# Neighborhood and differential attention block with a product-key expert retrieval layer

A Trainium2 kernel in raw Bass, and a series of changes to it. Each change is traced through the code, then its result is given.

The kernel first runs a fixed list of matmul groups over eight PSUM banks: the tensor engine fills `bank[g % BANKS]`, and the scalar or vector engine evacuates it, counted by `pe_group`, `act_evac` and `dve_evac`. In the second phase the vector engine picks 16 experts for each of 32 heads (4 tiles of 8) in `choose`, and the Pool queue gathers their rows into `downs` and `ups`. The vector engine forms dot products with `u_cur`, the scalar engine turns them into gate terms and diagonal matrices, and the tensor engine sums the weighted `ups` rows into banks 0 and 1. `take_sums` copies those banks to `sums`, counted by `sum_read`, and the vector engine adds the residual and normalises. Most vector instructions that depend on each other are ordered by `dve_step`, whose expected value is carried through the loops as `base`.

## The inputs

The reference program's inputs, by name, type and shape:

~~~text
x: float32 [1, 512, 1024]
c: float32 [1, 1024]
w_ada: float32 [1, 1024, 6144]
b_ada: float32 [1, 6144]
w_in: float32 [1, 1024, 3072]
w_out: float32 [1, 1024, 1024]
na_rpb: float32 [1, 8, 15, 31]
t5_bias: float32 [32, 4]
lambda_q1: float32 [1, 64]
lambda_k1: float32 [1, 64]
lambda_q2: float32 [1, 64]
lambda_k2: float32 [1, 64]
diff_subln: float32 [1, 128]
ln1_g: float32 [1, 1024]
ln1_b: float32 [1, 1024]
w_query: float32 [1, 1024, 2048]
sub_keys: float32 [1, 2, 128, 128]
expert_down: float32 [1, 16384, 1024]
expert_up: float32 [1, 16384, 1024]
ln2_g: float32 [1, 1024]
ln2_b: float32 [1, 1024]
~~~

## The kernel

This version passes the check below. Parts that the changes do not touch are left out, as marked.

~~~python
import math
from contextlib import ExitStack
import numpy as np
import concourse.bass as bass
from concourse import mybir
F32 = mybir.dt.float32
U32 = mybir.dt.uint32
ALU = mybir.AluOpType
ACT = mybir.ActivationFunctionType
AX_X = mybir.AxisListType.X
P = 128
D = 1024
SEQ = 512
TILES = SEQ // P
KB = D // P
HALF = 512
GRID_W = 64
GRID_H = SEQ // GRID_W
NA_HEADS, DH = 8, 64
WIN_ROWS, WIN_COLS = 8, 16
RPB_R, RPB_C = 2 * WIN_ROWS - 1, 2 * WIN_COLS - 1
DIFF_HEADS = 4
T5_BUCKETS, T5_MAX_DIST = 32, 128
PEER_HEADS, NKEYS, TOPK = 8, 128, 16
LN_EPS = 1e-5
ALPHA = 2.0 ** 0.25
LAMBDA_INIT = 0.8 - 0.6 * math.exp(-0.0)
NEG_BIG = -1e30
REMOVED = -3.4e38
T5_SPAN = SEQ + 3 * P
BANKS = 8
WSLOTS = 5
ADA_CHUNKS, IN_CHUNKS = 12, 6
ADA_FIRST = 4
STREAM = [("ada", i) for i in range(ADA_FIRST)]
# ... lines 36 to 38 left out
CHUNKS = len(STREAM)
ATT = [(t, h) for t in range(TILES) for h in range(NA_HEADS + DIFF_HEADS)]
NA_BIAS_SLOT = [0, 1]
T5_SLOT = 2
OUT_SLOT = [3, 4]
QUERY_SLOT = [0, 1, 2, 3]
DOWN_SLOTS, UP_SLOTS = 8, 16
HEADS = TILES * PEER_HEADS
LAG = 4
def maps_of(a):
    return 1 if ATT[a][1] < NA_HEADS else 2
# ... lines 50 to 72 left out
GROUPS = phase_a_groups()
INDEX = {g: i for i, g in enumerate(GROUPS)}
ON_DVE = ("ada", "scores", "values", "out")
def evacuated(g):
    on_dve = GROUPS[g][0] in ON_DVE
    return on_dve, sum((GROUPS[i][0] in ON_DVE) == on_dve for i in range(g + 1))
LAST_PROJ = INDEX[("proj", (STREAM.index(("proj", IN_CHUNKS - 1)), IN_CHUNKS - 1, 3))]
LAST_ADA = INDEX[("ada", (CHUNKS - 1, ADA_CHUNKS - 1, 0))]
EVAC = [evacuated(g) for g in range(len(GROUPS))]
MAPS_BEFORE = [sum(maps_of(b) for b in range(a)) for a in range(len(ATT) + 1)]
DIFFS_BEFORE = [sum(maps_of(b) == 2 for b in range(a)) for a in range(len(ATT) + 1)]
def build(nc, x, c, w_ada, b_ada, w_in, w_out, na_rpb, t5_bias, lambda_q1, lambda_k1, lambda_q2,
# ... lines 85 to 87 left out
    with ctx:
        def sb(name, shape, dt=F32):
            return ctx.enter_context(nc.sbuf_tensor(name, shape, dt))
        def sem(name):
            return ctx.enter_context(nc.semaphore(name))
# ... lines 93 to 129 left out
        ups = region_qw[:, region_q:region_q + UP_SLOTS * D].rearrange("p (r d) -> p r d", d=D)
        zeros = region_qw[:, 4096:4096 + HALF]
        diag = region_qw[:, 4608:5120].rearrange("p (r m) -> p r m", r=4)
        gate_arg = region_qw[:, 7168:7680]
# ... lines 134 to 142 left out
        probs_t = misc[:, 3072:4096].rearrange("p (r k s) -> p r k s", r=2, k=4)
        head_scores = misc[:, 2048:2304].rearrange("p (a n) -> p a n", a=2)
        top_v = misc[:, 2304:2336].rearrange("p (a k) -> p a k", a=2)
        top_i = misc[:, 2336:2368].bitcast(U32).rearrange("p (a k) -> p a k", a=2)
        best_v = misc[:, 2368:2384]
        top_if = misc[:, 2560:2592].rearrange("p (a k) -> p a k", a=2)
# ... lines 149 to 176 left out
        bank = [ctx.enter_context(nc.psum_tensor(f"bank{i}", [P, HALF], F32)) for i in range(BANKS)]
        na_scr = nc.dram_tensor("na_scr", [GRID_W * NA_HEADS * RPB_R * GRID_W], F32, kind="Internal")
        t5_scr = nc.dram_tensor("t5_scr", [DIFF_HEADS * P * (D + 1)], F32, kind="Internal")
# ... lines 180 to 199 left out
        lam_exp = sem("lam_exp")
        dve_step = sem("dve_step")
        pool_step = sem("pool_step")
        var_ready = sem("var_ready")
        rstd_ready = sem("rstd_ready")
        h_ready = sem("h_ready")
        exp_done = sem("exp_done")
        diff_done = sem("diff_done")
        mixed_ready = sem("mixed_ready")
        u_ready = sem("u_ready")
        max_ready = sem("max_ready")
        ada_summed = sem("ada_summed")
        idx_ready = sem("idx_ready")
        pool_paced = sem("pool_paced")
        dve_paced = sem("dve_paced")
        act_paced = sem("act_paced")
        down_idx_copied = sem("down_idx_copied")
        up_idx_copied = sem("up_idx_copied")
        down_in = [sem(f"down_in{i}") for i in range(DOWN_SLOTS)]
        up_in = [sem(f"up_in{i}") for i in range(UP_SLOTS)]
        down_free = sem("down_free")
        up_free = sem("up_free")
        dots_done = sem("dots_done")
        act_done = sem("act_done")
        weight_done = sem("weight_done")
        weight_copied = sem("weight_copied")
        diag_done = sem("diag_done")
        slot_summed = sem("slot_summed")
        zero_set = sem("zero_set")
        tile_summed = sem("tile_summed")
        sum_read = sem("sum_read")
        sums_free = sem("sums_free")
        var2_ready = sem("var2_ready")
# ... lines 233 to 240 left out
        def _(sp):
            sp.dma_start(x_sb[:, :, :], x[0].rearrange("(t p) d -> p t d", p=P)).then_inc(x_in, 16)
            sp.dma_start(c_col, c.rearrange("a (k p) -> p (a k)", p=P), allow_slow_non_contiguous=True).then_inc(tables_in, 16)
            sp.dma_start(na_place_sb, na_place).then_inc(tables_in, 16)
            sp.dma_start(t5_place_sb, t5_place).then_inc(tables_in, 16)
            sp.dma_start(t5_lhs, t5_bias).then_inc(tables_in, 16)
            sp.dma_start(keys_nat, sub_keys[0].rearrange("a n k -> n a k")).then_inc(tables_in, 16)
            sp.wait_ge(ones_set, 1)
            sp.dma_start(rpb_t[0:RPB_C, :], na_rpb[0].rearrange("h r c -> c (h r)"), allow_slow_non_contiguous=True).then_inc(rpb_in, 16)
            for i, v in enumerate((lambda_q1, lambda_k1, lambda_q2, lambda_k2)):
                sp.dma_start(lam_in[:, i, :], v[0].partition_broadcast(P)).then_inc(rows_in, 16)
# ... lines 252 to 254 left out
            def chunk_used(n):
                kind, i = STREAM[n]
                if kind == "ada":
                    sp.wait_ge(ada_summed, i + 1)
                else:
                    sp.wait_ge(pe_group, INDEX[("proj", (n, i, 3))] + 1)
            def load_chunk(n):
                kind, i = STREAM[n]
                src = (w_ada if kind == "ada" else w_in)[0, :, i * HALF:(i + 1) * HALF]
                if n >= WSLOTS:
                    chunk_used(n - WSLOTS)
                sp.dma_start(w_slot[n % WSLOTS], src.rearrange("(k p) n -> p k n", p=P))\
                  .then_inc(w_in_slot[n % WSLOTS], 16)
# ... lines 268 to 282 left out
            def load_na_bias(t):
                for half in range(2):
                    r = 2 * t + half
                    sp.dma_start(w_flat[NA_BIAS_SLOT[t % 2]][64 * half:64 * half + 64, :].rearrange("p (h s) -> p h s", h=NA_HEADS),
                                 bass.AP(na_scr, (WIN_ROWS - 1 - r) * GRID_W,
                                         [[NA_HEADS * RPB_R * GRID_W, GRID_W], [RPB_R * GRID_W, NA_HEADS],
                                          [1, SEQ]])).then_inc(na_bias_in[t % 2], 16)
# ... lines 290 to 326 left out
        def _(pool):
            steps = [0]
            def link(ins):
                steps[0] += 1
                ins.then_inc(pool_step, 1)
                pool.wait_ge(pool_step, steps[0])
            nc.gpsimd.memset(rpb_t, 1.0).then_inc(ones_set, 1)
# ... lines 334 to 336 left out
            nc.gpsimd.iota(iota16[:, :], [[1, TOPK]], base=0, channel_multiplier=0,
                           allow_small_or_imprecise_dtypes=True).then_inc(consts, 1)
            link(nc.gpsimd.memset(neg_half, -0.5))
            n = 0
# ... lines 341 to 346 left out
            def gather_downs(head, k):
                pool.wait_ge(idx_ready, head + 1)
                nc.gpsimd.tensor_copy(cur_idx[:, k, :], expert_idx[:, bass.ds(head * TOPK, TOPK)])\
                  .then_inc(down_idx_copied, 1)
                pool.wait_ge(down_idx_copied, head + 1)
                for j in range(TOPK):
                    if j % 4 == 0:
                        pool.wait_ge(down_free, head * TOPK + j + 4)
                        pool.sem_inc(pool_paced, 1)
                    nc.gpsimd.indirect_dma_start(
                        downs[j % DOWN_SLOTS], None, expert_down[0],
                        bass.IndirectOffsetOnAxis(cur_idx[:, k, j:j + 1], 0)).then_inc(down_in[j % DOWN_SLOTS], 16)
            def gather_ups(head, k):
                nc.gpsimd.tensor_copy(cur_idx[:, 2 + k, :], expert_idx[:, bass.ds(head * TOPK, TOPK)])\
                  .then_inc(up_idx_copied, 1)
                pool.wait_ge(up_idx_copied, head + 1)
                for j in range(TOPK):
                    if j % 4 == 0:
                        pool.wait_ge(up_free, head * TOPK + j + 4)
                        pool.sem_inc(pool_paced, 1)
                    nc.gpsimd.indirect_dma_start(
                        ups[:, j, :], None, expert_up[0],
                        bass.IndirectOffsetOnAxis(cur_idx[:, 2 + k, j:j + 1], 0)).then_inc(up_in[j], 16)
# ... lines 370 to 380 left out
        def _(pe):
            def product(ps, pairs):
                last = None
                for i, (a, b) in enumerate(pairs):
                    last = nc.tensor.matmul(ps, a, b, start=(i == 0), stop=(i == len(pairs) - 1))
                return last
# ... lines 387 to 389 left out
            for g, (kind, args) in enumerate(GROUPS):
                ps = bank[g % BANKS]
                if g >= BANKS:
                    on_dve, count = EVAC[g - BANKS]
                    pe.wait_ge(dve_evac if on_dve else act_evac, count)
                if kind == "na_table":
                    j, = args
# ... lines 397 to 480 left out
                elif kind == "key_scores":
                    t, b = args
                    pe.wait_ge(act_evac, EVAC[INDEX[("query", (t, b))]][1])
                    for i in range(4):
                        last = nc.tensor.matmul(ps[:, i * P:(i + 1) * P], query_t[:, 4 * b + i, :],
                                                keys_t[:, i % 2, :], start=True, stop=True)
                last.then_inc(pe_group, 1)
            pe.wait_ge(pe_group, len(GROUPS))
            pe.sem_inc(up_free, UP_SLOTS)
            pe.wait_ge(zero_set, 1)
            with pe.Fori(0, TILES) as t:
                pe.wait_ge(sum_read, t * 2 + 2)
                for s in range(2):
                    nc.tensor.matmul(bank[s][:, :], zeros[:, 0:P], zeros, start=True, stop=False)
                with pe.Fori(0, PEER_HEADS // 2) as pair:
                    for k in range(2):
                        for j in range(TOPK):
                            at = (t * (PEER_HEADS // 2) + pair) * 2 * TOPK + k * TOPK + j
                            pe.wait_ge(diag_done, at + 1)
                            pe.wait_ge(up_in[j], ((t * (PEER_HEADS // 2) + pair) * 2 + k + 1) * 16)
                            for s in range(2):
                                last = nc.tensor.matmul(bank[s][:, :], diag[:, j % 4, :],
# ... lines 503 to 505 left out
                for s in range(2):
                    last = nc.tensor.matmul(bank[s][:, :], zeros[:, 0:P], zeros, start=False, stop=True)
                last.then_inc(tile_summed, 1)
        @block.scalar
        def _(act):
            act.wait_ge(tables_in, 80)
            nc.scalar.activation(c_exp, c_col, ACT.Exp, scale=-1.0).then_inc(c_exp_done, 1)
            act.wait_ge(lam_sum, 2)
            nc.scalar.activation(lam, lam, ACT.Exp).then_inc(lam_exp, 1)
            for g, (kind, args) in enumerate(GROUPS):
                ps = bank[g % BANKS]
                if kind == "scores":
                    a, m = args
                    slot = (a % 3) * 2 + m
                    act.wait_ge(max_ready, MAPS_BEFORE[a] + m + 1)
                    nc.scalar.activation(probs[:, a % 3, m, :], probs[:, a % 3, m, :], ACT.Exp,
                                         bias=max_neg[:, slot:slot + 1],
                                         accum_out=row_sum[:, slot:slot + 1]).then_inc(exp_done, 1)
                if kind in ON_DVE:
                    continue
                act.wait_ge(pe_group, g + 1)
                scale = 1.0
                if kind == "na_table":
                    j, = args
# ... lines 530 to 537 left out
                elif kind == "h_t":
                    t, s = args
                    if (t, s) == (0, 0):
                        act.wait_ge(t5_written, 16)
                    dst = h_t[:, 4 * s:4 * s + 4, t * P:(t + 1) * P]
                    ps = ps[:, :].rearrange("p (k s) -> p k s", k=4)
                elif kind == "proj":
                    _, which, b = args
                    if (which, b) == (0, 0):
                        act.wait_ge(na_written, 16)
                    if which % 3 == 2:
                        dst = v_sb[:, b, (which // 3) * HALF:(which // 3 + 1) * HALF]
                    else:
                        dst = qk_t[:, (which // 3) * 8 + (which % 3) * 4 + b, :]
                        if which % 3 == 0:
                            scale = DH ** -0.5
                elif kind == "probs_t":
                    a, = args
# ... lines 556 to 559 left out
                elif kind == "u_t":
                    t, s = args
                    dst = u_t[:, 4 * s:4 * s + 4, :].rearrange("p k s -> p (k s)")
                elif kind == "query":
                    t, b = args
                    dst = query_t[:, 4 * b:4 * b + 4, :].rearrange("p k s -> p (k s)")
                elif kind == "key_scores":
                    t, b = args
                    at = t * PEER_HEADS + 2 * b
                    if (t, b) == (0, 0):
                        act.wait_ge(u_ready, TILES)
                    dst = key_scores[:, at:at + 2, :].rearrange("p h n -> p (h n)")
                nc.scalar.activation(dst, ps if kind in ("keys_t", "na_table", "h_t") else ps[:, :], ACT.Copy, scale=scale).then_inc(act_evac, 1)
            def front(head, k):
                act.wait_ge(dots_done, head + 1)
                act.sem_inc(act_paced, 1)
                nc.scalar.activation(gate_exps[:, k, :], gate_arg[:, bass.ds(head * TOPK, TOPK)], ACT.Exp,
                                     accum_out=gate_sum[:, k:k + 1]).then_inc(act_done, 1)
                nc.scalar.activation(acts[:, k, :], dots_all[:, bass.ds(head * TOPK, TOPK)], ACT.Gelu)\
                  .then_inc(act_done, 1)
            def diagonals(head, k):
                act.wait_ge(weight_done, head + 1)
                act.sem_inc(act_paced, 1)
                nc.scalar.activation(slot_w[:, k, :], weights[:, bass.ds(head * TOPK, TOPK)], ACT.Copy)\
                  .then_inc(weight_copied, 1)
                act.wait_ge(weight_copied, head + 1)
                for j in range(TOPK):
                    act.wait_ge(up_free, head * TOPK + j + UP_SLOTS - 4 + 1)
                    nc.scalar.activation(diag[:, j % 4, :], ident[:, :], ACT.Copy,
                                         scale=slot_w[:, k, j:j + 1]).then_inc(diag_done, 1)
            def take_sums(t):
                act.wait_ge(sums_free, t + 1)
                act.wait_ge(tile_summed, t + 1)
                for s in range(2):
                    nc.scalar.activation(sums[:, s * HALF:(s + 1) * HALF], bank[s][:, :], ACT.Copy).then_inc(sum_read, 1)
            def deviation(t):
                act.wait_ge(var2_ready, t + 1)
                nc.scalar.activation(rstd4[:, 0:1], mean_var[:, 1:2], ACT.Sqrt, bias=var4[:, 0:1]).then_inc(sqrt_done, 1)
            def weigh(pair):
                for k in range(2):
                    front(pair * 2 + k, k)
                    diagonals(pair * 2 + k, k)
            nc.scalar.activation(zeros.rearrange("p (a m) -> p a m", a=4), ident[:, :].unsqueeze(1)
                                 .to_broadcast([P, 4, P]), ACT.Copy, scale=0.0).then_inc(zero_set, 1)
            act.sem_inc(sum_read, 2)
            pairs = PEER_HEADS // 2
            weigh(0)
            with act.Fori(0, TILES - 1) as t:
                with act.Fori(1, pairs) as pair:
                    weigh(t * pairs + pair)
                take_sums(t)
                weigh(t * pairs + pairs)
                deviation(t)
            with act.Fori((TILES - 1) * pairs + 1, TILES * pairs) as pair:
                weigh(pair)
            take_sums(TILES - 1)
            deviation(TILES - 1)
        @block.vector
        def _(dve):
            v = nc.vector
            steps = [0]
            norms = [0]
            def link(ins):
                steps[0] += 1
                ins.then_inc(dve_step, 1)
                dve.wait_ge(dve_step, steps[0])
            def statistics(src):
                for s in range(2):
                    last = v.bn_stats(stats[:, s, :], src[:, s * HALF:(s + 1) * HALF])
                link(last)
                link(v.bn_aggr(mean_var, stats[:, :, :]))
            def rsqrt_var(width):
                norms[0] += 1
                dve.wait_ge(rstd_ready, norms[0])
            def normalise(dst, src):
                statistics(src)
                v.tensor_copy(var4[:, 0:1], mean_var[:, 1:2]).then_inc(var_ready, 1)
                rsqrt_var(1)
                link(v.tensor_scalar(dst, src, mean_var[:, 0:1], rstd4[:, 0:1], ALU.subtract, ALU.mult))
            v.memset(ones, 1.0)
            dve.wait_ge(tables_in, 80)
            v.tensor_copy(t5_rep, t5_lhs.unsqueeze(2).to_broadcast([T5_BUCKETS, DIFF_HEADS, P])).then_inc(c_ready, 2)
            dve.wait_ge(c_exp_done, 1)
            link(v.tensor_scalar_add(c_exp, c_exp, 1.0))
# ... lines 644 to 646 left out
            for i in range(2):
                v.tensor_tensor_reduce(out=lam_in[:, 2 * i, :], in0=lam_in[:, 2 * i, :], in1=lam_in[:, 2 * i + 1, :],
                                       scale=1.0, scalar=0.0, op0=ALU.mult, op1=ALU.add,
                                       accum_out=lam[:, i:i + 1]).then_inc(lam_sum, 1)
            dve.wait_ge(lam_exp, 1)
# ... lines 652 to 656 left out
            for g, (kind, args) in enumerate(GROUPS):
                ps = bank[g % BANKS]
                if kind == "ada":
# ... lines 660 to 676 left out
                    part, s = n // 2, n % 2
                    dst = (mods_a[:, part, :] if part < 2 else mods[:, part - 2, :])[:, s * HALF:(s + 1) * HALF]
                    v.scalar_tensor_tensor(out=dst, in0=ps[:, :], scalar=0.0 if part in (0, 3) else 1.0, in1=dst,
                                           op0=ALU.add, op1=ALU.add).then_inc(dve_evac, 1)
                elif kind == "h_t" and args[1] == 0:
# ... lines 682 to 689 left out
                elif kind == "scores":
# ... lines 691 to 697 left out
                    if h < NA_HEADS:
                        bias = w_flat[NA_BIAS_SLOT[t % 2]][:, h * SEQ:(h + 1) * SEQ]
                    else:
                        lo = SEQ - P - t * P
                        bias = t5_bias_sb[:, h - NA_HEADS, lo:lo + SEQ]
                    dve.wait_ge(pe_group, g + 1)
                    v.tensor_tensor_reduce(out=probs[:, a % 3, m, :], in0=ps[:, :], in1=bias, scale=1.0,
                                           scalar=-3.0e38, op0=ALU.add, op1=ALU.max,
                                           accum_out=row_max[:, slot:slot + 1]).then_inc(dve_evac, 1)
                    dve.wait_ge(dve_evac, EVAC[g][1])
                    v.tensor_scalar_mul(max_neg[:, slot:slot + 1], row_max[:, slot:slot + 1], -1.0)\
                     .then_inc(max_ready, 1)
                elif kind == "values":
# ... lines 711 to 713 left out
                    if h < NA_HEADS:
                        slot = (a % 3) * 2
                        v.tensor_scalar(mixed[:, t, h * DH:(h + 1) * DH], ps[:, 0:DH], row_inv[:, slot:slot + 1],
                                        None, ALU.mult).then_inc(dve_evac, 1)
                    else:
                        lo = HALF + (h - NA_HEADS) * P
                        v.tensor_copy(mixed[:, t, lo:lo + P], ps[:, 0:P]).then_inc(dve_evac, 1)
                    if h == NA_HEADS + DIFF_HEADS - 1:
                        dve.wait_ge(dve_evac, EVAC[g][1])
# ... lines 723 to 732 left out
                        link(last)
                        v.tensor_tensor(o4, o4, subln[:, :].unsqueeze(1).to_broadcast([P, DIFF_HEADS, P]),
                                        ALU.mult).then_inc(mixed_ready, 1)
                elif kind == "out":
# ... lines 737 to 752 left out
                        link(v.tensor_tensor(tmp, tmp, mods[:, 2, :], ALU.mult))
                        v.tensor_tensor(u_sb[:, t, :], tmp, mods[:, 1, :], ALU.add).then_inc(u_ready, 1)
                        dve.wait_ge(u_ready, t + 1)
                if kind == "scores" and args[1] == maps_of(args[0]) - 1 and args[0] >= 1:
                    finish_maps(v, dve, link, args[0] - 1, row_inv, row_sum, exp_done, neg_lambda, probs, diff_done)
                if kind == "probs_t" and args[0] == len(ATT) - 2:
                    finish_maps(v, dve, link, len(ATT) - 1, row_inv, row_sum, exp_done, neg_lambda, probs, diff_done)
            local = [0]
            def step(base, ins):
                local[0] += 1
                ins.then_inc(dve_step, 1)
                dve.wait_ge(dve_step, base + local[0])
            def step_alone(base, ins):
                step(base, ins)
                dve.sem_inc(dve_paced, 1)
            def choose_head(base, at):
                local[0] = 0
                step_alone(base, v.tensor_copy(head_scores, key_scores_of(at)))
                for a in range(2):
                    s = head_scores[:, a, :]
                    step_alone(base, v.max(top_v[:, a, 0:8], s))
                    step_alone(base, v.max_index(top_i[:, a, 0:8], top_v[:, a, 0:8], s))
                    step_alone(base, v.match_replace(s, top_v[:, a, 0:8], s, REMOVED))
                    step_alone(base, v.max(top_v[:, a, 8:16], s))
                    step_alone(base, v.max_index(top_i[:, a, 8:16], top_v[:, a, 8:16], s))
                step_alone(base, v.tensor_tensor(cand.rearrange("p (i j) -> p i j", i=TOPK),
                                           top_v[:, 0, :].unsqueeze(2).to_broadcast([P, TOPK, TOPK]),
                                           top_v[:, 1, :].unsqueeze(1).to_broadcast([P, TOPK, TOPK]), ALU.add))
                step_alone(base, v.max(best_v[:, 0:8], cand))
                step_alone(base, v.max_index(best_j[:, 0:8], best_v[:, 0:8], cand))
                step_alone(base, v.match_replace(cand, best_v[:, 0:8], cand, REMOVED))
                step_alone(base, v.max(best_v[:, 8:16], cand))
                step_alone(base, v.max_index(best_j[:, 8:16], best_v[:, 8:16], cand))
                v.tensor_scalar(best_ju[:, 0, :], best_j, 4, None, ALU.logical_shift_right)
                v.tensor_scalar(best_ju[:, 1, :], best_j, 15, None, ALU.bitwise_and)
                step(base, v.tensor_copy(top_if, top_i))
                step(base, v.tensor_copy(best_jf, best_ju))
                step(base, v.tensor_tensor(match.rearrange("p a k e -> p (a k) e"),
                                           best_jf.rearrange("p a k -> p (a k)").unsqueeze(2)
                                           .to_broadcast([P, 2 * TOPK, TOPK]),
                                           iota16[:, :].unsqueeze(1).to_broadcast([P, 2 * TOPK, TOPK]), ALU.is_equal))
                step(base, v.tensor_tensor(match, match, top_if.unsqueeze(2).to_broadcast([P, 2, TOPK, TOPK]), ALU.mult))
                step(base, v.tensor_reduce(found, match, AX_X, ALU.add))
                v.scalar_tensor_tensor(out=expert_idx[:, at * TOPK:(at + 1) * TOPK] if isinstance(at, int)
                                       else expert_idx[:, bass.ds(at * TOPK, TOPK)],
                                       in0=found[:, 0, :], scalar=float(NKEYS), in1=found[:, 1, :],
                                       op0=ALU.mult, op1=ALU.add).then_inc(idx_ready, 1)
            def key_scores_of(at):
                return key_scores[:, bass.ds(at, 1), :].rearrange("p h (a n) -> p (h a) n", a=2)
            def choose(head, base):
                choose_head(base, head)
                step(base, v.tensor_tensor(at_head(gate_arg, head), best_v, best_v[:, 0:1].to_broadcast([P, TOPK]),
                                           ALU.subtract))
                assert local[0] == CHOOSE_STEPS
            def at_head(a, head):
                return a[:, head * TOPK:(head + 1) * TOPK] if isinstance(head, int) else a[:, bass.ds(head * TOPK, TOPK)]
            def weigh(head, k, base):
                dve.wait_ge(act_done, (head + 1) * 2)
                local[0] = 0
                step(base, v.reciprocal(gate_sum[:, k:k + 1], gate_sum[:, k:k + 1]))
                v.scalar_tensor_tensor(out=at_head(weights, head), in0=gate_exps[:, k, :],
                                       scalar=gate_sum[:, k:k + 1], in1=acts[:, k, :],
                                       op0=ALU.mult, op1=ALU.mult).then_inc(weight_done, 1)
            def heads(pair, tile, base, weighs=True, choose_more=True):
                u_row = u_sb[:, tile, :] if isinstance(tile, int) else \
                    u_sb[:, bass.ds(tile, 1), :].rearrange("p a d -> p (a d)")
                v.tensor_copy(u_cur, u_row).then_inc(dve_step, 1)
                dve.wait_ge(dve_step, base + 1)
                dve.sem_inc(dve_paced, 1)
                base = base + 1
                for k in range(2):
                    head = pair * 2 + k
                    for j in range(TOPK):
                        slot = j % DOWN_SLOTS
                        dve.wait_ge(down_in[slot], (head * 2 + j // DOWN_SLOTS + 1) * 16)
                        v.tensor_tensor_reduce(out=downs[slot], in0=downs[slot], in1=u_cur, scale=1.0,
                                               scalar=0.0, op0=ALU.mult, op1=ALU.add,
                                               accum_out=dots[:, k, j:j + 1]).then_inc(down_free, 1)
                    dve.wait_ge(down_free, (head + 1) * TOPK + DOWN_SLOTS)
                    v.tensor_copy(at_head(dots_all, head), dots[:, k, :]).then_inc(dots_done, 1)
                    if weighs:
                        weigh(head - LAG, k, base)
                        base = base + 1
                    if choose_more:
                        choose(head + 2, base)
                        base = base + CHOOSE_STEPS
            dve.wait_ge(consts, 2)
            dve.wait_ge(act_evac, EVAC[INDEX[("key_scores", (0, 0))]][1])
            v.memset(var4[:, 0:1], LN_EPS)
            dve.sem_inc(down_free, DOWN_SLOTS)
            first = steps[0]
            choose(0, first)
            choose(1, first + CHOOSE_STEPS)
            dve.wait_ge(act_evac, EVAC[INDEX[("key_scores", (0, 3))]][1])
            def residual(t, base):
                local[0] = 0
                dve.wait_ge(sum_read, t * 2 + 4)
                step(base, v.tensor_tensor(sums, sums, mods[:, 3, :], ALU.mult))
                step(base, v.scalar_tensor_tensor(out=sums, in0=x_sb[:, t, :] if isinstance(t, int) else
                                                  x_sb[:, bass.ds(t, 1), :].rearrange("p a d -> p (a d)"),
                                                  scalar=ALPHA, in1=sums, op0=ALU.mult, op1=ALU.add))
                for s in range(2):
                    last = v.bn_stats(stats[:, s, :], sums[:, s * HALF:(s + 1) * HALF])
                step(base, last)
                dve.sem_inc(dve_paced, 1)
                v.bn_aggr(mean_var, stats[:, :, :]).then_inc(var2_ready, 1)
                assert local[0] == RESIDUAL_STEPS
            def finish(t, base):
                local[0] = 0
                dve.wait_ge(sqrt_done, t + 1)
                step(base, v.reciprocal(rstd4[:, 1:2], rstd4[:, 0:1]))
                step(base, v.tensor_scalar(sums, sums, mean_var[:, 0:1], rstd4[:, 1:2], ALU.subtract, ALU.mult))
                step(base, v.tensor_tensor(sums, sums, ln2_rows[:, 0, :], ALU.mult))
                assert local[0] == NORM_STEPS
                dve.wait_ge(y_free, t + 1)
                v.tensor_tensor(ln_tmp[:, 1, :], sums, ln2_rows[:, 1, :], ALU.add).then_inc(y_ready, 1)
                dve.wait_ge(y_ready, t + 1)
                dve.sem_inc(sums_free, 1)
            def round_of(t, base, last):
                pairs = PEER_HEADS // 2
                with dve.Fori(0, pairs - 1) as pair:
                    heads((t + 1) * pairs + pair, t + 1, base + pair * PAIR_STEPS)
                base = base + (pairs - 1) * PAIR_STEPS
                residual(t, base)
                base = base + RESIDUAL_STEPS
                heads((t + 1) * pairs + pairs - 1, t + 1, base, choose_more=not last)
                finish(t, base + PAIR_STEPS - (2 * CHOOSE_STEPS if last else 0))
            first += 2 * CHOOSE_STEPS
            with dve.Fori(0, LAG // 2) as pair:
                heads(pair, 0, first + pair * (PAIR_STEPS - 2), weighs=False)
            first += LAG // 2 * (PAIR_STEPS - 2)
            dve.wait_ge(act_evac, EVAC[INDEX[("key_scores", (TILES - 1, 3))]][1])
            with dve.Fori(0, (PEER_HEADS - LAG) // 2) as pair:
                heads(pair + LAG // 2, 0, first + pair * PAIR_STEPS)
            first += (PEER_HEADS - LAG) // 2 * PAIR_STEPS
            dve.sem_inc(sums_free, 1)
            dve.wait_ge(ln2_in, 32)
            with dve.Fori(0, TILES - 2) as t:
                round_of(t, first + t * ROUND_STEPS, False)
            first += (TILES - 2) * ROUND_STEPS
            round_of(TILES - 2, first, True)
            first += ROUND_STEPS - 2 * CHOOSE_STEPS
            with dve.Fori(0, LAG // 2) as pair:
                for k in range(2):
                    weigh(pair * 2 + k + HEADS - LAG, k, first + pair * 2 + k)
            residual(TILES - 1, first + LAG)
            finish(TILES - 1, first + LAG + RESIDUAL_STEPS)
CHOOSE_STEPS, RESIDUAL_STEPS, NORM_STEPS = 23, 3, 3
PAIR_STEPS = 1 + 2 * (CHOOSE_STEPS + 1)
ROUND_STEPS = PEER_HEADS // 2 * PAIR_STEPS + RESIDUAL_STEPS + NORM_STEPS
def finish_maps(v, dve, link, a, row_inv, row_sum, exp_done, neg_lambda, probs, diff_done):
    lo = (a % 3) * 2
    n = maps_of(a)
    dve.wait_ge(exp_done, MAPS_BEFORE[a + 1])
    link(v.reciprocal(row_inv[:, lo:lo + n], row_sum[:, lo:lo + n]))
    if n == 2:
        link(v.tensor_tensor(row_inv[:, lo + 1:lo + 2], row_inv[:, lo + 1:lo + 2], neg_lambda, ALU.mult))
        link(v.tensor_scalar(probs[:, a % 3, 1, :], probs[:, a % 3, 1, :], row_inv[:, lo + 1:lo + 2], None, ALU.mult))
        v.scalar_tensor_tensor(out=probs[:, a % 3, 0, :], in0=probs[:, a % 3, 0, :], scalar=row_inv[:, lo:lo + 1],
                               in1=probs[:, a % 3, 1, :], op0=ALU.mult, op1=ALU.add).then_inc(diff_done, 1)
def na_placement():
    col = np.arange(GRID_W)
    start = np.clip(col - WIN_COLS // 2, 0, GRID_W - WIN_COLS)
    valid = (col[None] >= start[:, None]) & (col[None] < start[:, None] + WIN_COLS)
    off = np.clip(col[None] - col[:, None], -(WIN_COLS - 1), WIN_COLS - 1) + WIN_COLS - 1
    place = np.zeros((T5_BUCKETS, GRID_W, GRID_W), np.float32)
    for o in range(RPB_C):
        place[o] = (off == o) & valid
    place[RPB_C] = np.where(valid, 0.0, NEG_BIG)
    return place.reshape(T5_BUCKETS, GRID_W * GRID_W)
def t5_placement():
    rel = np.arange(D) - (SEQ - 1)
    half = T5_BUCKETS // 2
    exact = half // 2
    n = np.abs(rel)
    far = np.maximum(n, 1).astype(np.float32)
    large = exact + (np.log(far / np.float32(exact)) / np.float32(math.log(T5_MAX_DIST / exact))
                     * np.float32(half - exact)).astype(np.int32)
    bucket = np.where(rel > 0, half, 0) + np.where(n < exact, n, np.minimum(large, half - 1))
    return (bucket[None] == np.arange(T5_BUCKETS)[:, None]).astype(np.float32)
_INS = ["x", "c", "w_ada", "b_ada", "w_in", "w_out", "na_rpb", "t5_bias", "lambda_q1", "lambda_k1",
        "lambda_q2", "lambda_k2", "diff_subln", "ln1_g", "ln1_b", "w_query", "sub_keys", "expert_down",
        "expert_up", "ln2_g", "ln2_b"]
def kernel(**inputs):
# ... lines 937 to 943 left out
    for name, a in given.items():
        arrays[f"in_{name}"] = a
        args.append(nc.dram_tensor(f"in_{name}", a.shape, mybir.dt.from_np(a.dtype), kind="ExternalInput").ap())
    args.append(nc.dram_tensor("out_x", (1, SEQ, D), F32, kind="ExternalOutput").ap())
# ... lines 948 to 951 left out
~~~

## The check

Each version is built for the chip and then run in the instruction-level simulator with its race detector on. The run must end, and the outputs must be finite and agree with the reference within bounds. A version can fail by a data race (a PSUM bank conflict among them), a semaphore race, a deadlock, NaN or inf, wrong values, a read of memory that it has not written, or a refusal by the build. The simulator fills memory that was never written with NaN and refuses most reads of bytes that still belong to an earlier tile.

## Change 1, to the kernel above

~~~diff
--- before.py
+++ after.py
@@ -813,7 +813,7 @@
                 v.scalar_tensor_tensor(out=at_head(weights, head), in0=gate_exps[:, k, :],
                                        scalar=gate_sum[:, k:k + 1], in1=acts[:, k, :],
                                        op0=ALU.mult, op1=ALU.mult).then_inc(weight_done, 1)
-            def heads(pair, tile, base, weighs=True, choose_more=True):
+            def heads(pair, tile, base, weighs=True, choose_last=True):
                 u_row = u_sb[:, tile, :] if isinstance(tile, int) else \
                     u_sb[:, bass.ds(tile, 1), :].rearrange("p a d -> p (a d)")
                 v.tensor_copy(u_cur, u_row).then_inc(dve_step, 1)
@@ -833,8 +833,8 @@
                     if weighs:
                         weigh(head - LAG, k, base)
                         base = base + 1
-                    if choose_more:
-                        choose(head + 2, base)
+                    if k == 0 or choose_last:
+                        choose(head + 1, base)
                         base = base + CHOOSE_STEPS
             dve.wait_ge(consts, 2)
             dve.wait_ge(act_evac, EVAC[INDEX[("key_scores", (0, 0))]][1])
@@ -875,9 +875,9 @@
                 base = base + (pairs - 1) * PAIR_STEPS
                 residual(t, base)
                 base = base + RESIDUAL_STEPS
-                heads((t + 1) * pairs + pairs - 1, t + 1, base, choose_more=not last)
-                finish(t, base + PAIR_STEPS - (2 * CHOOSE_STEPS if last else 0))
-            first += 2 * CHOOSE_STEPS
+                heads((t + 1) * pairs + pairs - 1, t + 1, base, choose_last=not last)
+                finish(t, base + PAIR_STEPS - (CHOOSE_STEPS if last else 0))
+            first += CHOOSE_STEPS
             with dve.Fori(0, LAG // 2) as pair:
                 heads(pair, 0, first + pair * (PAIR_STEPS - 2), weighs=False)
             first += LAG // 2 * (PAIR_STEPS - 2)
@@ -891,7 +891,7 @@
                 round_of(t, first + t * ROUND_STEPS, False)
             first += (TILES - 2) * ROUND_STEPS
             round_of(TILES - 2, first, True)
-            first += ROUND_STEPS - 2 * CHOOSE_STEPS
+            first += ROUND_STEPS - CHOOSE_STEPS
             with dve.Fori(0, LAG // 2) as pair:
                 for k in range(2):
                     weigh(pair * 2 + k + HEADS - LAG, k, first + pair * 2 + k)
~~~

The change makes heads choose the head one ahead of the one whose dot products it forms instead of two ahead, and recounts the step offsets, while choose(0) and choose(1) still run before the loops. Two things are to be checked: whether each base passed to heads equals the dve_step increments issued before it, and whether idx_ready reaches head + 1 only once that head's columns of expert_idx are final.

`choose` issues 23 counted steps (`CHOOSE_STEPS`), each adding 1 to `dve_step`. With F the value of `first` before them, `choose(0, first)` and `choose(1, first + CHOOSE_STEPS)` bring `dve_step` to F + 46, and the last step waits for that value. The single `first += CHOOSE_STEPS` then gives the first `heads` call a base of F + 23.

There `v.tensor_copy(u_cur, u_row)` will raise `dve_step` to F + 47, but `dve.wait_ge(dve_step, base + 1)` asks for F + 24 and passes at once. The following `v.tensor_tensor_reduce` waits only for a gather on `down_in[slot]` and reads `in1=u_cur`. The Trainium skill (VectorE: DVE Perf Modes) says the pipeline drain does not make a same-engine read after a write safe, so this read races the copy.

`idx_ready` is 2 after the early calls. `choose(head + 1, base)` at head 0 recomputes head 1 and makes it 3, so `gather_downs` for head 2 passes before head 2 is chosen. That second fault comes later: it follows head 0's 16 reductions, the first of which already races.

Verdict: it fails with a data race.

Result: the version failed with a data race.

~~~text
RaceCondition: Single-core race (core 0)
READ(mods) without proper synchronization with prior op WRITE(mods) which is DVE instruction #641, but this READ is only synchronized with DVE instructions through #640.
Prior Instruction I-5256 : DVE TensorCopy out=[dt.float32@mods_set:[[4096, 128], [1, 1024]]] in=[dt.float32@region_v_set:[[4096, 128], [1, 1024]]]  update:S[dve_step]++1
Current Instruction I-5272 : DVE TENSOR_TENSOR_REDUCE wait:S[down_in0]>=R[DVE_tmp_5269] out=[dt.float32@big_set:[[38912, 128], [1, 1024]], dt.float32@big_set+38528:[[38912, 128], [1, 1]]] in=[dt.float32@big_set:[[38912, 128], [1, 1024]], dt.float32@mods_set:[[4096, 128], [1, 1024]], 0, 1] isa_opcode=174 verify=True op_name=TENSOR_TENSOR_REDUCE rd1_en=True subdim=0 shape=CustomDveShape.TTSS imm2=0.0 row=1 perf_max=0 stateful=False 
~~~

## Change 2, to the kernel above

~~~diff
--- before.py
+++ after.py
@@ -212,7 +212,6 @@
         idx_ready = sem("idx_ready")
         pool_paced = sem("pool_paced")
         dve_paced = sem("dve_paced")
-        act_paced = sem("act_paced")
         down_idx_copied = sem("down_idx_copied")
         up_idx_copied = sem("up_idx_copied")
         down_in = [sem(f"down_in{i}") for i in range(DOWN_SLOTS)]
@@ -572,14 +571,12 @@
                 nc.scalar.activation(dst, ps if kind in ("keys_t", "na_table", "h_t") else ps[:, :], ACT.Copy, scale=scale).then_inc(act_evac, 1)
             def front(head, k):
                 act.wait_ge(dots_done, head + 1)
-                act.sem_inc(act_paced, 1)
                 nc.scalar.activation(gate_exps[:, k, :], gate_arg[:, bass.ds(head * TOPK, TOPK)], ACT.Exp,
                                      accum_out=gate_sum[:, k:k + 1]).then_inc(act_done, 1)
                 nc.scalar.activation(acts[:, k, :], dots_all[:, bass.ds(head * TOPK, TOPK)], ACT.Gelu)\
                   .then_inc(act_done, 1)
             def diagonals(head, k):
                 act.wait_ge(weight_done, head + 1)
-                act.sem_inc(act_paced, 1)
                 nc.scalar.activation(slot_w[:, k, :], weights[:, bass.ds(head * TOPK, TOPK)], ACT.Copy)\
                   .then_inc(weight_copied, 1)
                 act.wait_ge(weight_copied, head + 1)
@@ -813,7 +810,7 @@
                 v.scalar_tensor_tensor(out=at_head(weights, head), in0=gate_exps[:, k, :],
                                        scalar=gate_sum[:, k:k + 1], in1=acts[:, k, :],
                                        op0=ALU.mult, op1=ALU.mult).then_inc(weight_done, 1)
-            def heads(pair, tile, base, weighs=True, choose_more=True):
+            def heads(pair, tile, base, weighs=True, choose_last=True):
                 u_row = u_sb[:, tile, :] if isinstance(tile, int) else \
                     u_sb[:, bass.ds(tile, 1), :].rearrange("p a d -> p (a d)")
                 v.tensor_copy(u_cur, u_row).then_inc(dve_step, 1)
@@ -833,8 +830,8 @@
                     if weighs:
                         weigh(head - LAG, k, base)
                         base = base + 1
-                    if choose_more:
-                        choose(head + 2, base)
+                    if k == 0 or choose_last:
+                        choose(head + 1, base)
                         base = base + CHOOSE_STEPS
             dve.wait_ge(consts, 2)
             dve.wait_ge(act_evac, EVAC[INDEX[("key_scores", (0, 0))]][1])
@@ -842,7 +839,6 @@
             dve.sem_inc(down_free, DOWN_SLOTS)
             first = steps[0]
             choose(0, first)
-            choose(1, first + CHOOSE_STEPS)
             dve.wait_ge(act_evac, EVAC[INDEX[("key_scores", (0, 3))]][1])
             def residual(t, base):
                 local[0] = 0
@@ -875,9 +871,9 @@
                 base = base + (pairs - 1) * PAIR_STEPS
                 residual(t, base)
                 base = base + RESIDUAL_STEPS
-                heads((t + 1) * pairs + pairs - 1, t + 1, base, choose_more=not last)
-                finish(t, base + PAIR_STEPS - (2 * CHOOSE_STEPS if last else 0))
-            first += 2 * CHOOSE_STEPS
+                heads((t + 1) * pairs + pairs - 1, t + 1, base, choose_last=not last)
+                finish(t, base + PAIR_STEPS - (CHOOSE_STEPS if last else 0))
+            first += CHOOSE_STEPS
             with dve.Fori(0, LAG // 2) as pair:
                 heads(pair, 0, first + pair * (PAIR_STEPS - 2), weighs=False)
             first += LAG // 2 * (PAIR_STEPS - 2)
@@ -891,7 +887,7 @@
                 round_of(t, first + t * ROUND_STEPS, False)
             first += (TILES - 2) * ROUND_STEPS
             round_of(TILES - 2, first, True)
-            first += ROUND_STEPS - 2 * CHOOSE_STEPS
+            first += ROUND_STEPS - CHOOSE_STEPS
             with dve.Fori(0, LAG // 2) as pair:
                 for k in range(2):
                     weigh(pair * 2 + k + HEADS - LAG, k, first + pair * 2 + k)
~~~

The change chooses each head one ahead instead of two, drops the early choose(1), recounts the step offsets, and removes the act_paced semaphore with its two increments. Two things are to be checked: whether every base handed to step matches the dve_step increments issued so far, and whether front and diagonals stay correctly ordered by dots_done and weight_done without act_paced.

One `choose` issues 23 counted steps, and `choose(0, first)` is followed by one `first += CHOOSE_STEPS`. A `heads` call adds 1 + 2 × 23 = 47 without `weighs`, which is `PAIR_STEPS - 2`, and 1 + 2 × 24 = 49 with it. A round adds 3 × 49 + 3 + 49 + 3 = 202, which is `ROUND_STEPS`. In the last round head 30 chooses head 31 and head 31 chooses nothing, so one 23 is missing, and both `finish` and `first` subtract one `CHOOSE_STEPS`. Every base equals the increments issued, and heads 0 to 31 are each chosen once, in order, so `idx_ready` at head + 1 names that head's columns. The choice of a head still comes before the vector engine's first wait for that head's gathers, so that wait cannot hold back the choice it depends on.

`front` waits for `dots_done` at head + 1. The copy that raises it writes `dots_all`, and the vector engine issues it after the `gate_arg` step of `choose(head)` has been waited for, in the previous head's turn or, for head 0, before the loops. `diagonals` waits for `weight_done` at head + 1, raised by the instruction that writes `weights`. The `act_paced` increments stood behind these waits and guarded no operand, so both orders hold without them.

Verdict: it passes the check.

Result: the version passed the check.

## Change 3, to the kernel above

~~~diff
--- before.py
+++ after.py
@@ -765,16 +765,23 @@
             def step_alone(base, ins):
                 step(base, ins)
                 dve.sem_inc(dve_paced, 1)
+            def side_step(ins):
+                local[0] += 1
+                ins.then_inc(dve_step, 1)
             def choose_head(base, at):
                 local[0] = 0
                 step_alone(base, v.tensor_copy(head_scores, key_scores_of(at)))
-                for a in range(2):
-                    s = head_scores[:, a, :]
-                    step_alone(base, v.max(top_v[:, a, 0:8], s))
-                    step_alone(base, v.max_index(top_i[:, a, 0:8], top_v[:, a, 0:8], s))
-                    step_alone(base, v.match_replace(s, top_v[:, a, 0:8], s, REMOVED))
-                    step_alone(base, v.max(top_v[:, a, 8:16], s))
-                    step_alone(base, v.max_index(top_i[:, a, 8:16], top_v[:, a, 8:16], s))
+                h0, h1 = head_scores[:, 0, :], head_scores[:, 1, :]
+                for lo in (0, 8):
+                    top = top_v[:, :, lo:lo + 8]
+                    where = top_i[:, :, lo:lo + 8]
+                    side_step(v.max(top[:, 0, :], h0))
+                    step_alone(base, v.max(top[:, 1, :], h1))
+                    side_step(v.max_index(where[:, 0, :], top[:, 0, :], h0))
+                    step_alone(base, v.max_index(where[:, 1, :], top[:, 1, :], h1))
+                    if lo == 0:
+                        side_step(v.match_replace(h0, top[:, 0, :], h0, REMOVED))
+                        step_alone(base, v.match_replace(h1, top[:, 1, :], h1, REMOVED))
                 step_alone(base, v.tensor_tensor(cand.rearrange("p (i j) -> p i j", i=TOPK),
                                            top_v[:, 0, :].unsqueeze(2).to_broadcast([P, TOPK, TOPK]),
                                            top_v[:, 1, :].unsqueeze(1).to_broadcast([P, TOPK, TOPK]), ALU.add))
~~~

The change interleaves the two key halves in choose_head, so that the first instruction of each pair increments dve_step without its own wait and the second waits for both. Two things are to be checked: whether every read of head_scores, top_v and top_i follows a dve_step wait covering its producer, and whether local[0] still ends at CHOOSE_STEPS.

`side_step` adds 1 to `local[0]` and attaches an increment of `dve_step`; the `step_alone` after it waits for `base + local[0]`. That value includes both increments of the pair, so the wait passes only when both instructions have completed. The copy into `head_scores` is waited for first. Then both `v.max` calls are waited for before either `v.max_index` reads `top`, both `v.max_index` calls before `v.match_replace` overwrites `h0` and `h1`, and both replacements before the second round's `v.max` reads them. Inside a pair the two instructions work on different halves: `h0`, `top[:, 0, :]` and `where[:, 0, :]` against `h1`, `top[:, 1, :]` and `where[:, 1, :]`, so neither needs the other. The `cand` sum and the `top_if` copy follow the last pair's wait, which covers all 16 columns of both halves.

The copy counts 1, the round at `lo` 0 counts 6 and the round at 8 counts 4, which makes 11. The `cand` sum and its five searches bring 17, the steps through `found` 22, and the `gate_arg` step 23. `local[0]` therefore ends at `CHOOSE_STEPS`, and every later base still matches.

Verdict: it passes the check.

Result: the version passed the check.
